# A change to a kernel

A Trainium2 kernel in raw Bass. Each change is traced through the code before it is run; then its result is given, and at the end why.

## The inputs

From the reference program:

~~~python
D_MODEL = 1024
BATCH = 1
SEQ = 256
DEPTH = 2
DEC_BATCH = 8
DEC_SEQ = 1
PAST_LEN = 2048
PAGE_SIZE = 128
N_RET_LAYERS = (DEPTH + 1) // 2
N_HG_LAYERS = DEPTH // 2
RET_HEADS = 4
RET_DK = D_MODEL // RET_HEADS
RET_DV = 2 * D_MODEL // RET_HEADS
RET_QK = RET_HEADS * RET_DK
RET_V = RET_HEADS * RET_DV
HG_EXPAND = 128
HG_HEADS = D_MODEL // HG_EXPAND
HG_DK = HG_EXPAND
HG_DV = D_MODEL // HG_HEADS
HG_W = HG_HEADS * HG_DK
D_FF = 2816
N_EXPERTS = 8
TOP_K = 2
D_FF_EXPERT = 3584
CHUNK = 64
ROPE_THETA = 10000.0
NORM_EPS = 1e-6
GN_EPS = 1e-5
kernel_name = "retnet_hgrn2_hybrid_moe_step"
F32 = jnp.float32
_drawn_inputs = setup_inputs
def setup_inputs(seed: int = 0) -> dict:
    key = jax.random.key(seed)
    ks = jax.random.split(key, 24)
    nrm = lambda k, shape, s: jax.random.normal(k, shape, F32) * s
    d = D_MODEL
    return {
        "x_prompt": nrm(ks[0], (BATCH, SEQ, d), 1.0),
        "x_sample": nrm(ks[1], (DEC_BATCH, DEC_SEQ, d), 1.0),
        "state_retention": nrm(ks[2], (N_RET_LAYERS, DEC_BATCH, RET_HEADS, RET_DK, RET_DV), 0.1),
        "state_hgrn": nrm(ks[3], (N_HG_LAYERS, DEC_BATCH, HG_HEADS, HG_DK, HG_DV), 0.5),
        "norm_mix_g": 1.0 + nrm(ks[4], (DEPTH, d), 0.02),
        "norm_ffn_g": 1.0 + nrm(ks[5], (DEPTH, d), 0.02),
        "final_norm_g": 1.0 + nrm(ks[6], (d,), 0.02),
        "ret_w_in": nrm(ks[7], (N_RET_LAYERS, d, 2 * RET_QK + 2 * RET_V), d ** -0.5),
        "ret_gn_g": 1.0 + nrm(ks[8], (N_RET_LAYERS, RET_V), 0.02),
        "ret_w_out": nrm(ks[9], (N_RET_LAYERS, RET_V, d), RET_V ** -0.5),
        "hg_w_in": nrm(ks[10], (N_HG_LAYERS, d, 4 * HG_W), d ** -0.5),
        "hg_lb_param": 1.0 + nrm(ks[11], (DEPTH, HG_W), 0.1),
        "hg_norm_g": 1.0 + nrm(ks[12], (N_HG_LAYERS, HG_HEADS * HG_DV), 0.02),
        "hg_w_out": nrm(ks[13], (N_HG_LAYERS, HG_HEADS * HG_DV, d), (HG_HEADS * HG_DV) ** -0.5),
        "ffn_w_gate": nrm(ks[14], (N_RET_LAYERS, d, D_FF), d ** -0.5),
        "ffn_w_up": nrm(ks[15], (N_RET_LAYERS, d, D_FF), d ** -0.5),
        "ffn_w_down": nrm(ks[16], (N_RET_LAYERS, D_FF, d), D_FF ** -0.5),
        "moe_router": nrm(ks[17], (N_HG_LAYERS, d, N_EXPERTS), d ** -0.5),
        "moe_w_gate": nrm(ks[18], (N_HG_LAYERS, N_EXPERTS, d, D_FF_EXPERT), d ** -0.5),
        "moe_w_up": nrm(ks[19], (N_HG_LAYERS, N_EXPERTS, d, D_FF_EXPERT), d ** -0.5),
        "moe_w_down": nrm(ks[20], (N_HG_LAYERS, N_EXPERTS, D_FF_EXPERT, d), D_FF_EXPERT ** -0.5),
    }
def setup_inputs(seed=0):
    import zlib
    import numpy as np
    out = dict(_drawn_inputs(seed))
    spreads = {}
    factors = {}
    for name, (base, spread) in spreads.items():
        noise = np.random.default_rng([zlib.crc32(name.encode()), seed]).standard_normal(out[name].shape)
        drawn = base * np.exp(spread * noise) if base else spread * noise
        out[name] = __import__('jax').numpy.asarray(drawn.astype(out[name].dtype))
    for name, factor in factors.items():
        out[name] = (out[name] * factor).astype(out[name].dtype)
    return out
~~~

## The kernel

This version passes the check below. Parts that the changes do not touch are left out, as marked.

~~~python
from contextlib import ExitStack
import numpy as np
import concourse.bass as bass
from concourse import mybir
ALU = mybir.AluOpType
ACT = mybir.ActivationFunctionType
F32 = mybir.dt.float32
F32R = mybir.dt.float32r
I32 = mybir.dt.int32
U32 = mybir.dt.uint32
AX = mybir.AxisListType
P = 128
D = 1024
# ... lines 14 to 22 left out
NE, FE = 8, 3584
C = 96
ROUNDS = -(-NT // C)
YROWS = -(-(ROUNDS * NE + 2) * C // P) * P
# ... lines 27 to 31 left out
HI_SLOT = 4
MOE_SLOT = (0, 3, 5, 6, 1, 2, 4, RING)
MRING = len(MOE_SLOT)
FPL = 4
# ... lines 36 to 41 stand in the diff
EXPERT = tuple((kind, h, z) for h in range(2) for kind in ("g", "u") for z in range(4)) + \
    tuple(("d", h, z) for h in range(2) for z in range(4))
EP = len(EXPERT)
GROUP_PIECES = 4
CONST = {}
_at = 0
for _n, _w in (("ident", P), ("mean_d", P), ("eps", 2),
               ("cos", NT), ("sin", NT), ("dmask", RH * 256), ("dout", 2 * RH), ("osel", NS), ("room", 96), ("ones", P), ("col_gn", 64), ("col_hg", 64), ("hsel", NS), ("work", 4 * NT),
               ("ltri", P), ("slot", C), ("exp8", 8), ("valid", 3), ("row_room", NP_), ("lvl", 7 * P), ("place", 1)):
# ... lines 51 to 54 left out
def constants():
# ... lines 56 to 94 left out
    put("slot", np.broadcast_to(np.arange(1, C + 1), (P, C)).astype(f))
    put("exp8", np.broadcast_to(np.arange(8), (P, 8)).astype(f))
    va = np.ones((P, 3), f)
    va[NS:, 2] = 0
    put("valid", va)
# ... lines 100 to 107 left out
GAMMA = [float(np.float32(1.0 - 2.0 ** (-5 - h))) for h in range(RH)]
# ... lines 109 to 136 left out
    order = []
    add = order.append
# ... lines 139 to 239 left out
def hybrid_step(nc, ins, outs):
    FILL, BANKS = fills()
    with ExitStack() as ctx:
        def sb(name, shape, dt=F32, scope=ctx):
            return scope.enter_context(nc.sbuf_tensor(name, shape, dt))
        def sem(name):
            return ctx.enter_context(nc.semaphore(name))
# ... lines 247 to 251 left out
            ring = sb("ring", [P, RING * PIECE], scope=mixers)
# ... lines 253 to 280 left out
        earena = sb("expert_arena", [P, 9776])
        ps = ctx.enter_context(nc.psum_tensor("ps", [P, 8, 512], F32))
        def piece(s):
            return ring[:, s * PIECE:(s + 1) * PIECE]
        def cc(name):
            a, b = CONST[name]
            return cst[:, a:b]
        ident, ones = cc("ident"), cc("ones")
        cos, sin = cc("cos"), cc("sin")
        dmask = cc("dmask").rearrange("p (h t) -> p h t", h=RH)
        dout = cc("dout").rearrange("p (s h) -> p s h", s=2)
        col_gn = cc("col_gn").rearrange("p (h m) -> p h m", h=2)
        col_hg = cc("col_hg").rearrange("p (h m) -> p h m", h=2)
        hsel = cc("hsel")
        lvl = cc("lvl").bitcast(I32).rearrange("p (l m) -> p l m", l=7)
        eps_n, eps_g = cc("eps")[:, 0:1], cc("eps")[:, 1:2]
        def part(tensor, a, *shape):
            n = int(np.prod(shape))
            v = tensor[:, a:a + n]
            if len(shape) == 2:
                return v.rearrange("p (a b) -> p a b", a=shape[0])
            if len(shape) == 3:
                return v.rearrange("p (a b c) -> p a b c", a=shape[0], b=shape[1])
            return v
# ... lines 305 to 322 left out
        o_sq = cc("work").rearrange("p (e t) -> p e t", e=4)
# ... lines 324 to 370 left out
        x_tok = part(earena, 0, 3, D)
        h_tok = part(earena, 3072, 3, D)
        gsel = part(earena, 6144, 3, C)
        act_g = part(earena, 6432, TG, GW)
        first_rows = part(earena, 6432, TG, 256)
        y_out = part(cst, CONST["ones"][0], TG, 512)
# ... lines 377 to 383 stand in the diff
        squares_at = [h_tok[:, 0, :], xe_mem[:, 0:D], hide_mem[:, 0:D]]
        RB = frees_at
        reff = part(earena, RB, 3)
        rstd_tok = part(earena, RB + 4, 3)
        sq_tok = part(earena, RB + 34, 2, 3)
        std_tok = part(earena, RB + 40, 3)
        sq_bias = part(earena, RB + 44, 3)
        top2 = part(earena, RB + 8, 3, 2)
        wsum = part(earena, RB + 16, 3)
        wab = part(earena, RB + 20, 2, 3)
        row_g = part(earena, RB + 370, 2, 3)
        last_row = part(earena, RB + 376, 2)
        in_last = part(earena, RB + 380, 2, 3)
        w_last = part(earena, RB + 388, 2, 3)
        w_early = part(earena, RB + 394, 2, 3)
        at_last = part(earena, RB + 400, 2, 3)
        w_slot = part(earena, RB + 408, 3)
        pos_slot = part(earena, RB + 412, 3)
        last_visit = earena[:, RB + 416:RB + 417].bitcast(I32)
        marks = part(earena, RB + 418, 32)
        last_sel = part(sel_mem, 0, TG, NT)
# ... lines 405 to 411 stand in the diff
        ixf = part(earena, RB + 160, 3, 8)
        oab = part(earena, RB + 184, 2, 3, 8)
        mm_ = part(earena, RB + 232, 3, 8)
        r1 = part(earena, RB + 288, 2, 3, 8)
        va = part(earena, RB + 336, 2, 3)
# ... lines 417 to 422 stand in the diff
        ya = part(ring, MOE_SLOT[0] * PIECE, 3, D)
        yb = part(ring, MOE_SLOT[1] * PIECE, 3, D)
        yf = x_tok
        y_scr = nc.dram_tensor("y_scr", (YROWS, D), F32)
# ... lines 427 to 491 left out
        route_ok = sem("rounds_ready")
        rows_ok = sem("output_rows_ready")
        sel_ok = sem("selection_ready")
        x_scattered = sem("x_rows_scattered")
        x_row_in = sem("expert_x_rows_in")
        xe_ok = sem("expert_x_ready")
        gate_ok = sem("expert_silu_ready")
        mult_ok = sem("expert_hidden_multiplied")
        turn_ok = sem("expert_hidden_ready")
        y_half_ok = sem("expert_y_half_copied")
        w_used = sem("expert_weights_used")
        y_ok = sem("expert_y_ready")
        y_store = sem("expert_y_stored")
        zero_ok = sem("zeros_ready")
# ... lines 506 to 511 stand in the diff
        last_y_full = sem("last_y_group_full")
        last_hi_ok = sem("last_y_high")
        last_lo_ok = sem("last_y_low")
# ... lines 515 to 520 left out
        def bank(name, parts=P):
            return ps[0:parts, FILL[name][0], :]
# ... lines 523 to 525 left out
        def frees(ins, name):
            ins.then_inc(bank_free[FILL[name][0]], 1)
# ... lines 528 to 530 left out
        rwi = ins["ret_w_in"][0].rearrange("(k p) n -> p k n", p=P)
        rwo = ins["ret_w_out"][0].rearrange("(k p) n -> p k n", p=P)
        fwg = ins["ffn_w_gate"][0].rearrange("(k p) n -> p k n", p=P)
        fwu = ins["ffn_w_up"][0].rearrange("(k p) n -> p k n", p=P)
        fwd = ins["ffn_w_down"][0].rearrange("(k p) n -> p k n", p=P)
        hwi = ins["hg_w_in"][0].rearrange("(k p) n -> p k n", p=P)
        hwo = ins["hg_w_out"][0].rearrange("(k p) n -> p k n", p=P)
# ... lines 538 to 620 left out
        moe_g = ins["moe_w_gate"][0].rearrange("e (p k) n -> p e k n", p=P)
        moe_u = ins["moe_w_up"][0].rearrange("e (p k) n -> p e k n", p=P)
# ... lines 623 to 625 left out
        def moe_blocks(kind, z):
            return 2 if kind != "d" else min(4, HB - 4 * z)
        def moe_source(e, kind, h, z):
            if kind == "d":
                rows = ins["moe_w_down"][0][bass.ds(e, 1), HALF * h:HALF * h + HALF, :]
                return rows.rearrange("e (p j) n -> p e (j n)", p=P)[:, :, PIECE * z:PIECE * z + D * moe_blocks(kind, z)]
            w = moe_g if kind == "g" else moe_u
            return w[:, bass.ds(e, 1), 2 * z:2 * z + 2, HALF * h:HALF * h + HALF]
# ... lines 634 to 637 left out
        def moe_bank(e, group):
            return 3 * ((e + group) % 2)
        X_AT = 12
        POS_BANK = 6
        last_bank = (0, 6, 2)
        ret_in = ins["state_retention"][0].rearrange("b h (k p) e -> b h p k e", p=P)
        ret_out = outs["ret_s"][0].rearrange("b h (k p) e -> b h p k e", p=P)
        ret_pout = outs["ret_p"][0, 0].rearrange("h (k p) e -> h p k e", p=P)
        hg_in = ins["state_hgrn"][0].rearrange("b h d e -> h d b e")
# ... lines 647 to 652 left out
        def _(sp):
            for t in range(2):
                sp.dma_start(x_in[:, t, :], ins["x_prompt"][0, P * t:P * t + P, :]).then_inc(x_arrived[t], 16)
            for n, (name, loads) in enumerate(dense):
                if n >= DRING:
                    consumed(sp, LAST_BLOCK[dense[n - DRING][0]])
                for j, (src, k, w) in enumerate(loads):
                    dst = piece(n % DRING)[:, j * k * w:(j + 1) * k * w].rearrange("p (k n) -> p k n", k=k)
                    if n + j == 0:
                        for a in range(2):
                            sp.dma_start(dst[:, :, P * a:P * a + P], src[:, :, P * a:P * a + P]).then_inc(first_arrived[a], 16)
                    else:
                        sp.dma_start(dst, src).then_inc(arrived[n % DRING], 16)
                a, b = CONST["dmask"][0], NCONST
                if n == 0:
                    sp.dma_start(cst[:, FIRST:a], ins["consts"][:, FIRST:a]).then_inc(s_rot, 16)
                if n == 2:
                    sp.dma_start(cst[:, a:b], ins["consts"][:, a:b]).then_inc(s_c2, 16)
            def reused(e, t):
                prev = t - MRING
                if prev < 0:
                    e, prev = e - 1, prev + EP
                sp.wait_ge(w_used, e * EP + (prev + 2))
            def load_piece(e, t):
# ... lines 677 to 683 stand in the diff
                    load_rows(2)
                if t < MRING and MOE_SLOT[t] == HI_SLOT + 1:
                    sp.wait_ge(hs_store, 16)
                    filled(sp, ("lv", 7, 3))
                elif t < MRING and MOE_SLOT[t] == HI_SLOT + 2:
                    filled(sp, ("hs", 1))
                    for j in range(2):
                        sp.wait_ge(hu_out[j], 16 * len(range(j, HH, HUNITS)))
                elif t < MRING and MOE_SLOT[t] < RING:
                    filled(sp, LAST_READ[MOE_SLOT[t]])
                    if MOE_SLOT[t] == N_SLOT:
                        sp.wait_ge(hu_out[2], 16 * len(range(2, HH, HUNITS)))
                elif t < MRING:
                    filled(sp, ("tok", 2, 1))
# ... lines 698 to 718 stand in the diff
            sp.dma_start(marks[0:1, 0:16], ins["consts"][0:1, 0:16]).then_inc(w_seen, 16)
            sp.wait_ge(y_store, last * 32 + 64)
            sp.dma_start(marks[0:1, 16:32], ins["consts"][0:1, 0:16]).then_inc(w_seen, 16)
            for t in range(3):
                sp.wait_ge(fin_ok, t + 1)
                if t < 2:
                    sp.dma_start(outs["y_p"][0, P * t:P * t + P, :], yf[:, t, :]).then_inc(out_done, 16)
                else:
                    sp.dma_start(outs["y_s"].rearrange("b s d -> (b s) d"), yf[0:NS, 2, :]).then_inc(out_done, 16)
        @block.gpsimd
        def _(pool):
# ... lines 730 to 765 left out
            by_tile = y_scr[:, :].rearrange("(t p) d -> p t d", p=P)
# ... lines 767 to 775 left out
            pool.dma_start(w_rt, ins["moe_router"][0].rearrange("(k p) e -> p k e", p=P)).then_inc(rt_in, 16)
            pool.dma_start(gfin, ins["final_norm_g"].partition_broadcast(P)).then_inc(rows_in, 16)
            freed(pool, ("lv", 4, 3))
            pool.dma_start(g_row, ins["norm_ffn_g"][1].partition_broadcast(P)).then_inc(rows_in, 16)
            filled(pool, ("hvar", 0))
            for c in range(4):
                pool.dma_start(g_group[32 * c:32 * c + 32, 0, :],
                               ins["norm_ffn_g"][1][256 * c:256 * c + 256].partition_broadcast(32)).then_inc(rows_in, 16)
# ... lines 784 to 786 left out
            pool.wait_ge(rows_ok, 1)
            pool.wait_ge(xe_ok, 1)
            for t in range(3):
                m = P if t < 2 else NS
                for w in range(2):
                    pool.indirect_dma_start(y_scr[:, :], bass.IndirectOffsetOnAxis(ap=rowi[0:m, w, t:t + 1], axis=0),
                                            h_tok[0:m, t, :], None).then_inc(x_scattered, 16)
            pool.wait_ge(w_seen, 32)
            for t in (2, 0, 1):
                m = P if t < 2 else NS
                for w, dst in enumerate((ya, yb)):
                    pool.indirect_dma_start(dst[0:m, t, :], None, y_scr[:, :],
                                            bass.IndirectOffsetOnAxis(ap=rowi[0:m, w, t:t + 1], axis=0))\
                        .then_inc(ya_in[t], 16)
        @block.scalar
        def _(act):
            A = nc.scalar
            steps = [0]
            def link(i):
                steps[0] += 1
                i.then_inc(act_step, 1)
                act.wait_ge(act_step, steps[0])
            act.dma_start(cst[:, 0:FIRST], ins["consts"][:, 0:FIRST]).then_inc(s_c, 16)
            act.dma_start(vrow_mix, ins["norm_mix_g"].rearrange("l (k p) -> (l k) p", p=P)).then_inc(s_mix, 16)
            act.dma_start(x_in[0:NS, 2, :], ins["x_sample"].rearrange("b s d -> (b s) d")).then_inc(x_arrived[2], 16)
            for src, r, n in ((ins["norm_ffn_g"].rearrange("l (k p) -> (l k) p", p=P), VEC["ffn"], 16),
# ... lines 813 to 827 left out
            def high_part(n):
# ... lines 829 to 834 left out
                A.copy(block_hi(n), block_raw(n)).then_inc(fw_hi_ok, 1)
# ... lines 836 to 850 left out
            def head_high(h):
                A.copy(o_hi[:, 4 * h:4 * h + 4, :], oT[:, 4 * h:4 * h + 4, :]).then_inc(o_hi_ok, 1)
# ... lines 853 to 873 left out
            for t in range(8 * RH + 16):
# ... lines 875 to 882 left out
                else:
                    ahead(("g", j))
                    freed(act, ("g", j))
                    A.activation(gT[:, j, :], gT[:, j, :], ACT.Silu).then_inc(g_silu, 1)
# ... lines 887 to 951 left out
            for n in range(F0, F1):
# ... lines 953 to 959 left out
                if kind == "fg":
                    freed(act, ("fg", i))
                    A.activation(sg[:, i % 2, :], sg[:, i % 2, :], ACT.Silu).then_inc(gs_ok, 1)
                if kind == "fu":
                    act.wait_ge(hid_full, i + 1)
                    A.copy(hid_hi[:, i, :], hid[:, i % 2, :]).then_inc(hid_hi_ok, 1)
# ... lines 966 to 980 left out
            def take(p):
# ... lines 982 to 992 left out
                if 5 <= p < HG_CROSS:
                    m = 1 << (p - 1)
                    freed(act, ("lv", 4, 3))
                    for j in range(4):
                        filled(act, ("lv", p, j))
                        for z in range(0, P, 2 * m):
                            i = A.copy(att[z:z + m, 2 * j:2 * j + 2, :, z + m:z + 2 * m].rearrange("p h a t -> p (h a) t"),
# ... lines 1000 to 1002 left out
            for h in range(HH):
                ahead(("hq", h))
                freed(act, ("hq", h))
                A.activation(hq[:, h, :], hq[:, h, :], ACT.Silu).then_inc(q_ok, 1)
            for t in range(16):
# ... lines 1008 to 1010 left out
                if 1 <= t <= 9:
                    filled(act, ("itr", t - 1))
                    o = bank(("itr", t - 1))
                    if t <= 8:
                        d = A.copy(i_tok[:, :, P * t - P:P * t], o[:, 0:256].rearrange("p (a e) -> p a e", a=2))
                    if t >= 2:
                        d = A.copy(s_rows[:, t - 2, :], o[:, 256:384])
                    frees(d, ("itr", t - 1))
                if t == 11:
                    for j in range(2):
                        filled(act, ("srow", j))
                        frees(A.copy(oH[:, 4 * j:4 * j + 4, NP_:NT].rearrange("p h (r c) -> p h c r", c=4),
                                     bank(("srow", j)).rearrange("p (h c r) -> p h c r", h=4, c=4)[:, :, :, 0:2]), ("srow", j))
                ahead((kind, i))
                if kind == "hg":
                    freed(act, (kind, i))
                    A.activation(hgt[:, i, :], hgt[:, i, :], ACT.Silu).then_inc(hgate_ok, 1)
# ... lines 1028 to 1033 left out
                if t == 12:
                    for j in range(4):
                        filled(act, ("ho", j))
                        frees(A.copy(oH[:, 2 * j:2 * j + 2, 0:NP_], bank(("ho", j)).rearrange("p (a t) -> p a t", a=2)),
# ... lines 1038 to 1044 left out
                if t == 13:
                    for j in range(2):
                        filled(act, ("hs", j))
                        frees(A.copy(hs_out[:, 4 * j:4 * j + 4, :], bank(("hs", j)).rearrange("p (a t) -> p a t", a=4)),
# ... lines 1049 to 1054 left out
                    A.activation(table_mark[:, 0:1], eps_n, ACT.Silu)
            for h in range(HH):
                freed(act, ("hrs", h))
                A.copy(oH_hi[:, h, :], oH[:, h, :]).then_inc(o_hi_ok, 1)
# ... lines 1059 to 1065 left out
            def x_rows(q):
                for t in range(3):
                    m = P if t < 2 else NS
                    frees(A.copy(x_tok[0:m, t, 512 * q:512 * q + 512], bank(("tok", t, q), m)), ("tok", t, q))
# ... lines 1070 to 1087 left out
            act.wait_ge(route_ok, 1)
            rounds = act.value_load(nri[0:1, 0:1], min_val=1, max_val=ROUNDS)
            act.sem_inc(y_store, 32)
            with act.Fori(0, rounds) as r:
                for e in range(NE):
# ... lines 1093 to 1114 stand in the diff
            for t in range(3):
                m = P if t < 2 else NS
                act.wait_ge(fin_in, t + 1)
                A.activation(squares_at[t][0:m], yf[0:m, t, :], ACT.Square, accum_out=fsum[0:m, t:t + 1]).then_inc(fin_sq, 1)
# ... lines 1119 to 1129 left out
        def _(dve):
            V = nc.vector
            steps = [0]
            def link(i):
                steps[0] += 1
                i.then_inc(dve_step, 1)
                dve.wait_ge(dve_step, steps[0])
# ... lines 1137 to 1150 left out
            def bounds():
                link(V.tensor_tensor(lbt[:, 0, :], a0, a1, ALU.max))
                link(V.tensor_tensor(lbt[:, 1, :], a0, lbt[:, 0, :], ALU.subtract))
                V.tensor_tensor(lbt[:, 2, :], a1, lbt[:, 0, :], ALU.subtract).then_inc(lb_in, 1)
            def bounds_of_exponentials():
                dve.wait_ge(lb_exp, 1)
                link(V.tensor_tensor(lbt[:, 3, :], lbt[:, 1, :], lbt[:, 2, :], ALU.add))
                link(V.reciprocal(lbt[:, 4, :], lbt[:, 3, :]))
                link(V.tensor_tensor(lbt[:, 1, :], lbt[:, 1, :], lbt[:, 4, :], ALU.mult))
                link(V.tensor_tensor(lbt[:, 2, :], lbt[:, 2, :], lbt[:, 4, :], ALU.mult))
                link(V.tensor_tensor(lbt[:, 5, :], lbt[:, 1, :], lbt[:, 2, :], ALU.add))
                link(V.tensor_tensor(lbt[:, 6, :], lbt[:, 5, :], lbt[:, 1, :], ALU.subtract))
                link(V.tensor_scalar(lbt[:, 7, :], lbt[:, 6, :], -1.0, 1.0, ALU.mult, ALU.add))
            def gain_low(n, hi, lo, k):
                dve.wait_ge(h_hi_ok, 8 * n + k + 1)
                V.scalar_tensor_tensor(out=lo[:, k, :], in0=xT[:, k, :], scalar=vec[:, GAIN[n] + k:GAIN[n] + k + 1],
                                       in1=hi[:, k, :].bitcast(F32), op0=ALU.mult, op1=ALU.subtract).then_inc(h_ready, 1)
            def row_scale(n):
                freed(dve, ("ms", n))
                link(V.reciprocal(rstd[:, :], std[:, :]))
# ... lines 1171 to 1173 left out
            def low_part(n):
                dve.wait_ge(fw_hi_ok, n + 1)
                V.tensor_tensor(block_lo(n), block_raw(n), block_hi(n).bitcast(F32), ALU.subtract).then_inc(fw_lo_ok, 1)
# ... lines 1177 to 1190 left out
            def rotate(a):
# ... lines 1192 to 1203 left out
                V.tensor_tensor(dst[:, t, :], rot[:, 0, :], rot[:, 1, :], ALU.subtract)
# ... lines 1205 to 1258 left out
            def head_low(h):
                dve.wait_ge(o_hi_ok, h + 1)
                V.tensor_tensor(o_lo[:, 4 * h:4 * h + 4, :], o_head(h), o_hi[:, 4 * h:4 * h + 4, :].bitcast(F32),
                                ALU.subtract).then_inc(o_ok, 1)
# ... lines 1263 to 1483 left out
            for t in range(16):
# ... lines 1485 to 1506 left out
                if t >= 13:
# ... lines 1508 to 1510 left out
                    if t == 15:
                        link(i)
# ... lines 1513 to 1515 left out
            for h in range(HH):
                dve.wait_ge(o_hi_ok, RH + h + 1)
                V.tensor_tensor(oH_lo[:, h, :], oH[:, h, :], oH_hi[:, h, :].bitcast(F32), ALU.subtract).then_inc(o_ok, 1)
# ... lines 1519 to 1524 left out
            V.memset(ixf, 0.0)
# ... lines 1526 to 1542 left out
            link(i)
# ... lines 1544 to 1548 left out
            V.tensor_copy(ixf[:, 0:2, :], ix[:, 0:2, :])
            link(V.tensor_copy(ixf[0:NS, 2, :], ix[0:NS, 2, :]))
            experts = cc("exp8").unsqueeze(1).to_broadcast([P, 3, 8])
            for w in range(2):
                i = V.tensor_tensor(oab[:, w], experts, ixf[:, :, w:w + 1].to_broadcast([P, 3, 8]), ALU.is_equal)
# ... lines 1554 to 1560 stand in the diff
            dve.wait_ge(mask_ok, 1)
            rk = bank(("rk", 0))[:, 0:32].rearrange("p (a e) -> p a e", a=4)
            link(V.scalar_tensor_tensor(out=reff, in0=rk[:, 0:3, 0], scalar=1.0, in1=mm_[:, :, 0], op0=ALU.add, op1=ALU.mult))
            for t in range(3):
                m = P if t < 2 else NS
                i = V.tensor_scalar(gsel[0:m, t, :], cc("slot")[0:m], reff[0:m, t:t + 1], rstd_tok[0:m, t:t + 1],
# ... lines 1567 to 1588 stand in the diff
                V.scalar_tensor_tensor(out=h_tok[0:m, t, :], in0=x_tok[0:m, t, :], scalar=rstd_tok[0:m, t:t + 1],
                                       in1=g_row[0:m, :], op0=ALU.mult, op1=ALU.mult).then_inc(h_tok_ok, 1)
            def turn_rows(rows, t0=0, t1=TG):
# ... lines 1592 to 1597 stand in the diff
                frees(V.tensor_tensor(first_rows[:, t0:t1], bank(("first", q))[:, 0:256 * (t1 - t0)].rearrange("p (t n) -> p t n", n=256),
                                      g_group.to_broadcast([P, t1 - t0, 256]), ALU.mult), ("first", q))
# ... lines 1600 to 1607 stand in the diff
            V.reciprocal(wsum, wsum)
            link(V.tensor_scalar(last_row[:, 1:2], last_row[:, 0:1], float(NE * C), None, ALU.mult))
            V.tensor_tensor(wab, top2.rearrange("p t w -> p w t"), wsum.unsqueeze(1).to_broadcast([P, 2, 3]), ALU.mult)
            V.tensor_scalar(in_last, row_g, last_row[:, 1:2], None, ALU.is_ge)
            link(V.tensor_scalar(at_last, row_g, last_row[:, 1:2], 1.0, ALU.subtract, ALU.add))
            V.tensor_tensor(w_last, wab, in_last, ALU.mult)
            link(V.tensor_tensor(at_last, at_last, in_last, ALU.mult))
            V.tensor_tensor(w_early, wab, w_last, ALU.subtract)
            V.tensor_tensor(w_slot, w_last[:, 0, :], w_last[:, 1, :], ALU.add)
            link(V.tensor_tensor(pos_slot, at_last[:, 0, :], at_last[:, 1, :], ALU.add))
            V.tensor_copy(pos_wide, pos_slot.unsqueeze(2).to_broadcast([P, 3, P])).then_inc(last_pos_ok, 1)
            dve.wait_ge(route_ok, 1)
            rounds = dve.value_load(nri[0:1, 0:1], min_val=1, max_val=ROUNDS)
# ... lines 1621 to 1648 stand in the diff
                m = P if t < 2 else NS
                dve.wait_ge(ya_in[t], 32)
                for w, y in enumerate((ya, yb)):
                    link(V.scalar_tensor_tensor(out=yf[0:m, t, :], in0=y[0:m, t, :], scalar=w_early[0:m, w, t:t + 1],
                                                in1=yf[0:m, t, :], op0=ALU.mult, op1=ALU.add))
            def late(t):
                m = P if t < 2 else NS
                dve.wait_ge(last_full, t + 1)
                V.scalar_tensor_tensor(out=yf[0:m, t, :].rearrange("p (a n) -> p a n", a=2),
                                       in0=ps[0:m, last_bank[t]:last_bank[t] + 2, :], scalar=w_slot[0:m, t:t + 1],
                                       in1=yf[0:m, t, :].rearrange("p (a n) -> p a n", a=2),
                                       op0=ALU.mult, op1=ALU.add).then_inc(fin_in, 1)
            def final(t):
                m = P if t < 2 else NS
                dve.wait_ge(fin_std, t + 1)
                link(V.reciprocal(frs[0:m, t:t + 1], fsum[0:m, t:t + 1]))
                V.scalar_tensor_tensor(out=yf[0:m, t, :], in0=yf[0:m, t, :], scalar=frs[0:m, t:t + 1],
# ... lines 1666 to 1672 stand in the diff
            for t in range(3):
                late(t)
            for t in range(3):
                final(t)
        @block.tensor
        def _(pe):
# ... lines 1679 to 1682 left out
            def close(ins, name):
                ins.then_inc(bank_full[FILL[name][0]], 1)
# ... lines 1685 to 1697 left out
            for _ in range(2):
                mm(ps[:, 3, :], ring[:, spare:spare + P], ring[:, spare:spare + 512])
# ... lines 1700 to 1713 left out
            for n in (512, 256):
                mm(ps[:, 3, 0:n], ring[:, spare:spare + P], ring[:, spare:spare + n])
            def mean_square_part(n, k):
# ... lines 1717 to 1720 left out
                i = mm(bank(("ms", n))[:, 0:NT], cc("mean_d"), sq_at[n][:, k, :], k == 0, k == KD - 1)
# ... lines 1722 to 1733 left out
            def mean_square_parts(n):
                claim(("mp", n))
                for k in range(KD):
# ... lines 1737 to 1739 left out
                    i = mm(ps[32 * c:32 * c + 32, FILL[("mp", n)][0], 0:NT], col_gn[:, 0, :], sq_at[n][:, k, :],
# ... lines 1741 to 1746 left out
            def product(n, x_hi, x_lo, ready=None, between=None):
# ... lines 1748 to 1752 left out
                for k in range(k0, k1):
# ... lines 1754 to 1757 left out
                    mm(o, block_hi(n)[:, k - k0, :], x_lo(kk) if x_lo is hid_lo else x_lo[:, kk, :], False, False)
# ... lines 1759 to 2051 left out
            def head_squares():
                claim(("hvar", 0))
                for h in range(HH):
                    pe.wait_ge(sq_ok, RH + 1 + h // 4)
                    c = h % 4
                    i = mm(ps[32 * c:32 * c + 32, FILL[("hvar", 0)][0], 0:NT], col_hg[:, h // 4, :], osq[:, h, :], h < 4, h >= 4)
# ... lines 2058 to 2110 left out
            claim(("rk", 0))
            rk = bank(("rk", 0))[:, 0:32].rearrange("p (a e) -> p a e", a=4)
            for s in range(2):
                mm(rk[:, s + 1:4, :], ones, mm_[:, s:s + 1, :].to_broadcast([P, 3 - s, 8]), s == 0, False)
            for s in range(3):
                m = P if s < 2 else NS
                mm(rk[:, s, :], cc("ltri")[0:m, :], mm_[0:m, s, :], False, False)
            close(mm(rk[:, 3, :], ones[0:NS, :], mm_[0:NS, 2, :], False, True), ("rk", 0))
            keep_busy(("hw", 5), 512, 128)
            pe.wait_ge(sel_ok, 1)
            for t in range(TG):
# ... lines 2122 to 2131 left out
            freed(pe, ("rk", 0))
            pe.sem_inc(w_used, 1)
            keep_busy(("hw", 5), 512, 384)
            pe.wait_ge(route_ok, 1)
            rounds = pe.value_load(nri[0:1, 0:1], min_val=1, max_val=ROUNDS)
            pe.wait_ge(last_ok, 1)
            last = pe.value_load(last_visit[0:1, 0:1], min_val=NE - 1, max_val=ROUNDS * NE - 1)
            pe.sem_inc(last_y_full, 1)
            with pe.Fori(0, rounds) as r:
                for e in range(NE):
                    n = r * NE + e
                    def rows_times(t, kind, h, z):
# ... lines 2144 to 2170 stand in the diff
                                    i = mm(ps[32 * c:32 * c + 32, b + g, :], hide[h][:, a, 32 * g:32 * g + 32], w,
                                           h == 0 and k == 0, h == 1 and k == HB - 2)
                        return i
                    for t, (kind, h, z) in enumerate(EXPERT):
                        if z == 0:
                            if (kind, h) == ("g", 0):
                                pe.wait_ge(xe_ok, n + 1)
                                pe.wait_ge(mult_ok, n * 2 + 1)
                            elif (kind, h) == ("u", 0):
                                pe.wait_ge(y_ok, n * 2 + 2)
                            elif (kind, h) == ("g", 1):
                                pe.wait_ge(gate_ok, n * 2 + 1)
                            elif (kind, h) == ("u", 1):
                                pe.wait_ge(mult_ok, n * 2 + 2)
                            else:
                                pe.wait_ge(gate_ok, n * 2 + 2)
                                pe.wait_ge(turn_ok, n * 2 + (h + 2))
                        pe.wait_ge(moe_arrived[t % MRING], n * (16 * (EP // MRING)) + 16 * (t // MRING + 1))
                        if e == NE - 1 and t == EP - 1:
                            i = last_hidden_by_group(t, z)
                        else:
                            i = hidden_times(t, h, z) if kind == "d" else rows_times(t, kind, h, z)
# ... lines 2193 to 2206 stand in the diff
                pe.wait_ge(last_hi_ok if y is y_hi else last_lo_ok, t + 1)
# ... lines 2208 to 2225 stand in the diff
          "ret_w_in", "ret_gn_g", "ret_w_out", "hg_w_in", "hg_lb_param", "hg_norm_g", "hg_w_out", "ffn_w_gate",
          "ffn_w_up", "ffn_w_down", "moe_router", "moe_w_gate", "moe_w_up", "moe_w_down"]
OUTPUTS = [("y_p", (1, NP_, D)), ("y_s", (NS, 1, D)), ("ret_p", (1, 1, RH, RDK, RDV)),
           ("ret_s", (1, NS, RH, RDK, RDV)), ("hg_p", (1, 1, HH, P, P)), ("hg_s", (1, NS, HH, P, P))]
def kernel(**inputs):
# ... lines 2231 to 2234 left out
    arrays["consts"] = constants()
    ins = {n: nc.dram_tensor("in_" + n, a.shape, mybir.dt.from_np(a.dtype), kind="ExternalInput").ap()
           for n, a in arrays.items()}
    outs = {n: nc.dram_tensor("out_" + n, s, F32, kind="ExternalOutput").ap() for n, s in OUTPUTS}
    hybrid_step(nc, ins, outs)
    r = run_bass_kernel_spmd(nc, [{"in_" + n: a for n, a in arrays.items()}], core_ids=[0])
    return tuple(r.results[0]["out_" + n] for n, _ in OUTPUTS)
~~~

## The check

Each version is built for the chip and then run in the instruction-level simulator with its race detector on. The run must end, and the outputs must be finite and agree with the reference within bounds. A version can fail by a data race, a semaphore race, a deadlock, NaN or inf, wrong values, a read of memory that it has not written, or a refusal by the build. The simulator fills memory that was never written with NaN and refuses most reads of bytes that still belong to an earlier tile. The race detector takes semaphore waits and drains, with what follows from them, as order. Queue order serves between TensorE's matmuls and transposes, except in the row-tile case below; on another engine it does not order a compute instruction's write after an earlier compute instruction's read, whatever the distance. It also counts as data races, when nothing orders them, two engines on one PSUM bank and 32-partition quadrant, reads included; two matmuls from different row tiles of one tiling mode into one bank and quadrant; and two Pool instructions in which different Q7 cores both read or both write the same 16 partitions, the cores being counted from each operand's start partition. A wait on an engine's compute instruction covers its earlier compute instructions. Most reads of SBUF or PSUM bytes last written under another tensor's name are refused, padding included.

## Change 1, to the kernel above

~~~diff
--- before.py
+++ after.py
@@ -36,6 +36,9 @@
 UNITS = 6
 ZERO_PARTS = 10
 TG = C // 32
+C_LAST = 64
+GROUPS = [TG] * (NE - 1) + [C_LAST // 32]
+TL = GROUPS[NE - 1]
 HALF = FE // 2
 GW = HALF // 4
 HB = HALF // P
@@ -377,7 +380,7 @@
         g_row = cst[:, CONST["lvl"][0] - 128:CONST["lvl"][1]]
         frees_at = 9264
         gfin = cst[:, CONST["dmask"][0]:CONST["dmask"][1]]
-        x_row = g_row[0:C]
+        x_row = g_row
         xe = part(xe_mem, 0, KD, C)
         g_group = part(hide_mem, 384, 1, 256)
         hide = [part(hide_mem, h * HB * C, HB, C) for h in range(2)]
@@ -405,7 +408,7 @@
         pos_wide = part(earena, 7776, 3, P)
         y_hi = part(ring_lo[MOE_SLOT[2]], 0, TG, 512)
         y_lo = part(ring_lo[MOE_SLOT[2]], TG * 512, TG, 512)
-        rounds_f = part(earena, RB + 28, 3)
+        rounds_f = part(earena, RB + 26, 5)
         nri = earena[:, RB + 32:RB + 33].bitcast(I32)
         m8 = part(earena, RB + 112, 3, 8)
         ix = earena[:, RB + 136:RB + 160].bitcast(U32).rearrange("p (a b) -> p a b", a=3)
@@ -417,6 +420,11 @@
         vt = part(earena, RB + 344, 2, 3)
         rowf = part(earena, RB + 352, 2, 3)
         rowi = earena[:, RB + 360:RB + 366].bitcast(U32).rearrange("p (a b) -> p a b", a=2)
+        counts = part(earena, RB + 452, 8)
+        visit_8 = part(earena, RB + 460, 8)
+        visit_of = part(earena, RB + 500, 2, 3)
+        to_last = part(earena, RB + 506, 2)
+        visit_expert = earena[:, RB + 470:RB + 478].bitcast(I32)
         red3 = part(earena, RB + 484, 3)
         fsum = part(earena, RB + 488, 3)
         frs = part(earena, RB + 492, 3)
@@ -506,6 +514,7 @@
         zero_stored = sem("zeros_stored")
         w_seen = sem("last_places_free")
         last_ok = sem("last_visit_known")
+        order_ok = sem("order_of_experts_ready")
         last_pos_ok = sem("last_positions_ready")
         last_pos_full = sem("last_positions_spread")
         last_sel_ok = sem("last_selection_ready")
@@ -677,7 +686,7 @@
                 kind, h, z = EXPERT[t]
                 sp.dma_start(moe_dest(kind, t, z), moe_source(e, kind, h, z)).then_inc(moe_arrived[t % MRING], 16)
             def load_rows(i):
-                sp.dma_start(x_row, y_scr[bass.ds(i * C, C), :]).then_inc(x_row_in, 16)
+                sp.dma_start(x_row, y_scr[bass.ds(i * C, P), :]).then_inc(x_row_in, 16)
             for t in range(EP):
                 if t == X_AT:
                     sp.wait_ge(x_scattered, 96)
@@ -698,21 +707,28 @@
                 else:
                     reused(0, t)
                 load_piece(0, t)
-            def expert(e, i):
+            def expert_of(v):
+                return sp.value_load(visit_expert[0:1, v:v + 1], min_val=0, max_val=NE - 1)
+            def visit(v, i):
+                e = expert_of(v)
                 for t in range(EP):
-                    if t == X_AT:
+                    if t == X_AT and v < NE - 1:
                         sp.wait_ge(xe_ok, i + 1)
                         load_rows(i + 2)
                     reused(i, t)
                     load_piece(e, t)
-            with sp.Fori(1, NE) as e:
-                expert(e, e)
+            sp.wait_ge(order_ok, 1)
+            for v in range(1, NE):
+                visit(v, v)
             sp.wait_ge(route_ok, 1)
             rounds = sp.value_load(nri[0:1, 0:1], min_val=1, max_val=ROUNDS)
             with sp.If(rounds > 1):
                 with sp.Fori(1, rounds) as r:
-                    with sp.Fori(0, NE) as e:
-                        expert(e, r * NE + e)
+                    sp.wait_ge(xe_ok, r * NE)
+                    load_rows(r * NE + 1)
+                    for v in range(NE):
+                        visit(v, r * NE + v)
+            sp.dma_start(marks[0:1, 0:16], ins["consts"][0:1, 0:16]).then_inc(x_row_in, 16)
             sp.wait_ge(last_ok, 1)
             last = sp.value_load(last_visit[0:1, 0:1], min_val=NE - 1, max_val=ROUNDS * NE - 1)
             sp.wait_ge(w_used, last * EP + (2 * MRING + 3))
@@ -1093,22 +1109,22 @@
                     i = r * NE + e
                     act.wait_ge(w_used, i * EP + 1)
                     act.wait_ge(y_store, i * 32 + 32)
-                    b = moe_bank(e - 1, 4)
+                    b, m = moe_bank(e - 1, 4), GROUPS[e - 1]
                     for q in range(2):
-                        A.copy(y_out[64 * q:64 * q + 32], ps[64 * q + 32:64 * q + 64, b:b + TG, :]).then_inc(y_half_ok, 1)
+                        A.copy(y_out[64 * q:64 * q + 32, 0:m], ps[64 * q + 32:64 * q + 64, b:b + m, :]).then_inc(y_half_ok, 1)
                     act.wait_ge(y_ok, i * 2 + 2)
-                    rows = y_scr[bass.ds(i * C, C), :].rearrange("(t s) n -> s t n", t=TG)
+                    rows = y_scr[bass.ds(i * C, 32 * m), :].rearrange("(t s) n -> s t n", t=m)
                     for q in range(2):
-                        act.dma_start(rows[:, :, 512 * q:512 * q + 512], y_out[64 * q:64 * q + 32]).then_inc(y_store, 16)
+                        act.dma_start(rows[:, :, 512 * q:512 * q + 512], y_out[64 * q:64 * q + 32, 0:m]).then_inc(y_store, 16)
                     for h in range(2):
                         act.wait_ge(w_used, i * EP + (2 * GROUP_PIECES * h + GROUP_PIECES + 1))
                         act.wait_ge(turn_ok, i * 2 + (h + 1))
-                        b = moe_bank(e, 2 * h)
-                        A.activation(act_g, ps[:, b:b + TG, 0:GW], ACT.Silu).then_inc(gate_ok, 1)
+                        b, m = moe_bank(e, 2 * h), GROUPS[e]
+                        A.activation(act_g[:, 0:m], ps[:, b:b + m, 0:GW], ACT.Silu).then_inc(gate_ok, 1)
             A.activation(red3[:, 0:1], eps_n, ACT.Sqrt)
-            for t in range(TG):
-                if t < TG - 1:
-                    act.wait_ge(last_y_full, rounds * (TG - 1) + t)
+            for t in range(TL):
+                if t < TL - 1:
+                    act.wait_ge(last_y_full, rounds * (TL - 1) + (t + 3 - TL))
                 else:
                     act.wait_ge(w_used, rounds * (NE * EP) + 1)
                 A.copy(y_hi[:, t, :], ps[:, moe_bank(NE - 1, 4) + t, :]).then_inc(last_hi_ok, 1)
@@ -1554,7 +1570,6 @@
             link(i)
             V.tensor_tensor(mm_[:, 0:2, :], oab[:, 0, 0:2, :], oab[:, 1, 0:2, :], ALU.add)
             V.tensor_tensor(mm_[0:NS, 2, :], oab[0:NS, 0, 2, :], oab[0:NS, 1, 2, :], ALU.add).then_inc(mask_ok, 1)
-            V.tensor_scalar(rowf, ixf[:, :, 0:2].rearrange("p t w -> p w t"), float(C), float(C), ALU.mult, ALU.add)
             dve.wait_ge(std_tok_ok, 3)
             V.reciprocal(rstd_tok, std_tok)
             filled(dve, ("rk", 0))
@@ -1567,22 +1582,45 @@
                                     ALU.is_equal, ALU.mult)
             i.then_inc(sel_ok, 1)
             V.tensor_tensor(r1, rk[:, 0:3, :].unsqueeze(1).to_broadcast([P, 2, 3, 8]), oab, ALU.mult)
-            frees(V.reduce_max(rounds_f[:, 0:1], rk[:, 3, :], AX.X), ("rk", 0))
+            V.reduce_max(rounds_f[:, 0:1], rk[:, 3, :], AX.X)
+            V.tensor_reduce(rounds_f[:, 3:4], rk[:, 3, 1:NE], AX.X, ALU.min)
+            frees(V.tensor_copy(counts, rk[:, 3, :]), ("rk", 0))
             freed(dve, ("rk", 0))
             V.tensor_scalar(rounds_f[:, 1:2], rounds_f[:, 0:1], float(C), 1.0, ALU.is_gt, ALU.add)
             V.tensor_scalar(rounds_f[:, 2:3], rounds_f[:, 0:1], float(2 * C), None, ALU.is_gt)
+            V.tensor_scalar(rounds_f[:, 4:5], rounds_f[:, 3:4], float(C_LAST), 1.0, ALU.is_gt, ALU.add)
             link(V.reduce_sum(va, r1, AX.X))
-            V.tensor_tensor(nri, rounds_f[:, 1:2], rounds_f[:, 2:3], ALU.add).then_inc(route_ok, 1)
+            V.scalar_tensor_tensor(out=nri, in0=rounds_f[:, 1:2], scalar=rounds_f[:, 4:5], in1=rounds_f[:, 2:3],
+                                   op0=ALU.max, op1=ALU.add).then_inc(route_ok, 1)
             for signal in (mult_ok, turn_ok, last_sel_ok):
                 dve.sem_inc(signal, 1)
             V.tensor_tensor(top2, m8[:, :, 0:2], m8[:, :, 0:1].to_broadcast([P, 3, 2]), ALU.subtract).then_inc(e_in, 1)
-            V.tensor_scalar(vt, va, float(C), None, ALU.is_ge)
-            link(V.tensor_tensor(rowf, rowf, va, ALU.add))
-            link(V.scalar_tensor_tensor(out=vt, in0=va, scalar=float(2 * C), in1=vt, op0=ALU.is_ge, op1=ALU.add))
-            V.scalar_tensor_tensor(out=rowi, in0=vt, scalar=float((NE - 1) * C), in1=rowf, op0=ALU.mult, op1=ALU.add)\
-                .then_inc(rows_ok, 1)
-            link(V.tensor_tensor(last_row[:, 0:1], rounds_f[:, 1:2], rounds_f[:, 2:3], ALU.add))
+            link(V.scalar_tensor_tensor(out=last_row[:, 0:1], in0=rounds_f[:, 1:2], scalar=rounds_f[:, 4:5],
+                                        in1=rounds_f[:, 2:3], op0=ALU.max, op1=ALU.add))
             V.tensor_scalar(last_visit, last_row[:, 0:1], float(NE), -1.0, ALU.mult, ALU.add).then_inc(last_ok, 1)
+            def swapped(out, e, scratch_):
+                V.tensor_scalar(scratch_, e, float(NE - 1), None, ALU.is_equal)
+                link(V.tensor_scalar(to_last[:, 1:2], to_last[:, 0:1], -1.0, float(NE - 1), ALU.mult, ALU.add))
+                link(V.scalar_tensor_tensor(out=scratch_, in0=e, scalar=to_last[:, 0:1], in1=scratch_,
+                                            op0=ALU.is_equal, op1=ALU.subtract))
+                return V.scalar_tensor_tensor(out=out, in0=scratch_, scalar=to_last[:, 1:2], in1=e,
+                                              op0=ALU.mult, op1=ALU.add)
+            def order_of_visits():
+                link(V.scalar_tensor_tensor(out=visit_8, in0=counts, scalar=rounds_f[:, 3:4], in1=cc("exp8"),
+                                            op0=ALU.is_equal, op1=ALU.mult))
+                link(V.reduce_max(to_last[:, 0:1], visit_8, AX.X))
+                swapped(visit_expert, cc("exp8"), visit_8).then_inc(order_ok, 1)
+            def rows_of_tokens():
+                link(swapped(visit_of, ixf[:, :, 0:2].rearrange("p t w -> p w t"), vt))
+                V.tensor_scalar(rowf, visit_of, float(C), float(C), ALU.mult, ALU.add)
+                link(V.tensor_scalar(visit_of, visit_of, float(NE - 1), float(C - C_LAST), ALU.is_equal, ALU.mult))
+                V.tensor_tensor(rowf, rowf, va, ALU.add)
+                V.tensor_scalar(vt, va, float(2 * C), None, ALU.is_ge)
+                link(V.tensor_tensor(va, va, visit_of, ALU.add))
+                link(V.scalar_tensor_tensor(out=vt, in0=va, scalar=float(C), in1=vt, op0=ALU.is_ge, op1=ALU.add))
+                link(V.scalar_tensor_tensor(out=vt, in0=visit_of, scalar=float((NE - 1) * C), in1=vt,
+                                            op0=ALU.add, op1=ALU.mult))
+                V.tensor_tensor(rowi, rowf, vt, ALU.add).then_inc(rows_ok, 1)
             def normed_rows(t):
                 m = P if t < 2 else NS
                 freed(dve, ("tok", t, 1))
@@ -1592,6 +1630,7 @@
                 return V.transpose(xe.rearrange("p k (t s) -> p t k s", t=TG)[:, t0:t1],
                                    rows[:, t0:t1].rearrange("p t (f b) -> p t b f", b=KD))
             dve.wait_ge(rows_in, 96)
+            order_of_visits()
             for q in range(2):
                 t0, t1 = 2 * q, min(2 * q + 2, TG)
                 filled(dve, ("first", q))
@@ -1600,8 +1639,10 @@
                 freed(dve, ("first", q))
                 i = turn_rows(first_rows, t0, t1)
             i.then_inc(xe_ok, 1)
+            rows_of_tokens()
             for t in range(3):
                 normed_rows(t)
+            dve.wait_ge(rows_ok, 1)
             V.tensor_copy(row_g, rowi)
             dve.wait_ge(e_ok, 1)
             link(V.tensor_tensor(wsum, top2[:, :, 0], top2[:, :, 1], ALU.add))
@@ -1621,28 +1662,29 @@
             with dve.Fori(0, rounds) as r:
                 for e in range(NE):
                     i = r * NE + e
-                    b = moe_bank(e - 1, 4)
+                    b, m = moe_bank(e - 1, 4), GROUPS[e - 1]
                     for q in range(2):
                         z = slice(64 * q, 64 * q + 32)
                         dve.wait_ge(y_half_ok, i * 2 + (q + 1))
-                        V.tensor_tensor(y_out[z], ps[z, b:b + TG, :], y_out[z], ALU.add).then_inc(y_ok, 1)
+                        V.tensor_tensor(y_out[z, 0:m], ps[z, b:b + m, :], y_out[z, 0:m], ALU.add).then_inc(y_ok, 1)
+                    m = GROUPS[e]
                     for h in range(2):
                         b = moe_bank(e, 2 * h + 1)
                         dve.wait_ge(gate_ok, i * 2 + (h + 1))
                         dve.wait_ge(w_used, i * EP + (2 * GROUP_PIECES * (h + 1) + 1))
-                        V.tensor_tensor(act_g, act_g, ps[:, b:b + TG, 0:GW], ALU.mult).then_inc(mult_ok, 1)
+                        V.tensor_tensor(act_g[:, 0:m], act_g[:, 0:m], ps[:, b:b + m, 0:GW], ALU.mult).then_inc(mult_ok, 1)
                         dve.wait_ge(mult_ok, i * 2 + (h + 2))
-                        V.transpose(hide[h].rearrange("p k (t s) -> p t k s", t=TG),
-                                    act_g.rearrange("p t (f b) -> p t b f", b=HB)).then_inc(turn_ok, 1)
+                        V.transpose(hide[h].rearrange("p k (t s) -> p t k s", t=TG)[:, 0:m],
+                                    act_g.rearrange("p t (f b) -> p t b f", b=HB)[:, 0:m]).then_inc(turn_ok, 1)
                     dve.wait_ge(x_row_in, i * 16 + 16)
-                    for t in range(TG):
+                    for t in range(GROUPS[(e + 1) % NE]):
                         for c in range(4):
                             j = V.transpose(xe[32 * c:32 * c + 32, :, 32 * t:32 * t + 32],
                                             x_row[32 * t:32 * t + 32, 256 * c:256 * c + 256].rearrange("p (f b) -> p b f", b=KD))
                     j.then_inc(xe_ok, 1)
                     if e == 0:
                         dve.wait_ge(last_pos_full, r + 1)
-                        for t in range(TG):
+                        for t in range(TL):
                             V.tensor_scalar(last_sel[:, t, :], ps[:, POS_BANK, 0:NT], 32.0 * t, cc("place"),
                                             ALU.subtract, ALU.is_equal).then_inc(last_sel_ok, 1)
             def early(t):
@@ -1666,7 +1708,7 @@
                                        in1=gfin[0:m, :], op0=ALU.mult, op1=ALU.mult).then_inc(fin_ok, 1)
             for t in (2, 0, 1):
                 early(t)
-            for t in range(TG):
+            for t in range(TL):
                 dve.wait_ge(last_hi_ok, t + 1)
                 V.tensor_tensor(y_lo[:, t, :], ps[:, moe_bank(NE - 1, 4) + t, :], y_hi[:, t, :].bitcast(F32), ALU.subtract)\
                     .then_inc(last_lo_ok, 1)
@@ -2144,27 +2186,27 @@
                         b = moe_bank(e, 2 * h + (kind == "u"))
                         for k in range(2 * z, 2 * z + 2):
                             w = moe_piece(t)[:, HALF * (k % 2):HALF * (k % 2) + HALF]
-                            for g in range(TG):
+                            for g in range(GROUPS[e]):
                                 for c in range(4):
                                     i = mm(ps[32 * c:32 * c + 32, b + g, 0:GW], xe[:, k, 32 * g:32 * g + 32],
                                            w[:, GW * c:GW * c + GW], k == 0, k == KD - 1)
                         return i
                     def last_hidden_by_group(t, z):
                         b = moe_bank(e, 4)
-                        for g in range(TG):
+                        for g in range(TL):
                             for k in range(4 * z, 4 * z + moe_blocks("d", z), 2):
                                 for c in range(4):
                                     a = k + c % 2
                                     w = moe_piece(t)[:, D * (a % 4) + 512 * (c // 2):D * (a % 4) + 512 * (c // 2) + 512]
                                     i = mm(ps[32 * c:32 * c + 32, b + g, :], hide[1][:, a, 32 * g:32 * g + 32], w,
                                            False, k == HB - 2)
-                            if g < TG - 1:
+                            if g < TL - 1:
                                 i.then_inc(last_y_full, 1)
                         return i
                     def hidden_times(t, h, z):
                         b = moe_bank(e, 4)
                         for k in range(4 * z, 4 * z + moe_blocks("d", z), 2):
-                            for g in range(TG):
+                            for g in range(GROUPS[e]):
                                 for c in range(4):
                                     a = k + c % 2
                                     w = moe_piece(t)[:, D * (a % 4) + 512 * (c // 2):D * (a % 4) + 512 * (c // 2) + 512]
@@ -2193,14 +2235,14 @@
                         i.then_inc(w_used, 1)
                         if e == 0 and t == 2 * GROUP_PIECES - 1:
                             pe.wait_ge(last_pos_ok, 1)
-                            pe.wait_ge(last_sel_ok, r * TG + 1)
+                            pe.wait_ge(last_sel_ok, r * TL + 1)
                             for s in range(3):
                                 m = P if s < 2 else NS
                                 i = mm(ps[:, POS_BANK, P * s:P * s + m], pos_wide[0:m, s, :], ident[0:m, 0:m])
                             i.then_inc(last_pos_full, 1)
             pe.wait_ge(mult_ok, last * 2 + 3)
             mm(ps[0:32, last_bank[2], 0:1], ident[:, 0:32], ident[:, 0:1])
-            pe.wait_ge(last_sel_ok, rounds * TG + 1)
+            pe.wait_ge(last_sel_ok, rounds * TL + 1)
             mm(ps[0:32, last_bank[2], 0:1], ident[:, 0:32], ident[:, 0:1])
             def select(s, t, y):
                 m = P if s < 2 else NS
@@ -2208,18 +2250,18 @@
                 for q in range(2):
                     z = slice(64 * q, 64 * q + 64)
                     i = mm(ps[0:m, last_bank[s] + q, :], last_sel[z, t, P * s:P * s + m], y[z, t, :],
-                           y is y_hi and t == 0, y is y_lo and t == TG - 1)
-                if y is y_lo and t == TG - 1:
+                           y is y_hi and t == 0, y is y_lo and t == TL - 1)
+                if y is y_lo and t == TL - 1:
                     i.then_inc(last_full, 1)
-            for t in range(TG - 1):
+            for t in range(TL - 1):
                 select(0, t, y_hi)
                 select(0, t, y_lo)
-            select(0, 2, y_hi)
+            select(0, TL - 1, y_hi)
             select(1, 0, y_hi)
-            select(0, 2, y_lo)
+            select(0, TL - 1, y_lo)
             select(1, 0, y_lo)
             for s in (1, 2):
-                for t in range(s % 2, TG):
+                for t in range(s % 2, TL):
                     select(s, t, y_hi)
                     select(s, t, y_lo)
 INPUTS = ["x_prompt", "x_sample", "state_retention", "state_hgrn", "norm_mix_g", "norm_ffn_g", "final_norm_g",
~~~

### Trace

**Step 1. The hunks in order.**
- Constants: `C_LAST = 64`, `GROUPS = [3]*7 + [2]`, `TL = 2`.
- `x_row` grows from 96 to 128 rows of `g_row`.
- `rounds_f` moves to RB+26 with width 5.
- New `counts`, `visit_8`, `visit_of`, `to_last`, `visit_expert` in `earena`.
- New semaphore `order_ok`.
- SP: `load_rows` reads P rows. Visits take their expert from `visit_expert`. The load in the last visit is dropped, one is added per later round, and a `marks` DMA increments `x_row_in`.
- ACT: group counts in copies, stores and Silu; the `last_y_full` wait.
- DVE: a new minimum, the rounds formula, `swapped`, `order_of_visits`, `rows_of_tokens`; group counts in the loop.
- PE: group counts in matmuls, `TL` in the last-visit code.

**Step 2. Space for the new names.** RB is 9264. `wab` ends at RB+25 and `rounds_f` takes RB+26..30, below `nri` at RB+32. `marks` ends at RB+449; `counts` is 452..459, `visit_8` 460..467, `visit_expert` 470..477, `red3` starts at 484, `frs` ends at 494, `visit_of` is 500..505 and `to_last` 506..507. The arena ends at RB+512. No printed name overlaps; aliases in omitted lines cannot be judged.

**Step 3. Rounds.** Are `rounds_f` columns 0 and 3 complete before `rounds_f[:, 1:2]` and `[:, 4:5]` read them? The `frees(V.tensor_copy(counts, ...))` follows both reductions, and `freed(dve, ("rk", 0))` waits on it; a wait covers earlier instructions. Columns 1, 2 and 4 are then covered by `link(V.reduce_sum(va, r1, AX.X))`. The argument order of `tensor_reduce` is not settled by the Trainium skill. The count is max(1+(max>96), 1+(min>64)) + (max>192), enough for a last visit of 64 rows per round, since the minimum of seven counts summing to at most 528 is at most 75.

**Step 4. The swap.** With L the chosen expert, `scratch = (e==L) - (e==7)`, and the result is e + scratch*(7-L). For e = L this gives 7, for e = 7 it gives L, for L = 7 nothing changes. In the first call, `visit_8` is overwritten after `link(V.reduce_max(to_last[:, 0:1], visit_8, AX.X))`, so that read is finished. `to_last[:, 1:2]` is written again in the second call, after the last read of it in `swapped(visit_expert, ...)`. Between the two stand `frees(V.tensor_tensor(first_rows...` and `freed(dve, ("first", q))`, which cover the earlier read.

**Step 5. Rows, values.** For v = 7, base 768. Position 64: `visit_of` is 32, va+32 = 96 gives vt = 1, the added amount is 32+672 = 704, row 1536 = 16*96, the first row of visit 15's block. For v = 2, position 96: 288+96+672 = 1056 = 11*96, visit 10's block. The arithmetic is right.

**Step 6. Rows, ordering on VectorE.** The sequence after the first link is:

`V.tensor_scalar(rowf, visit_of, float(C), float(C), ALU.mult, ALU.add)`
`link(V.tensor_scalar(visit_of, visit_of, float(NE - 1), float(C - C_LAST), ALU.is_equal, ALU.mult))`

Is the overwrite of `visit_of` (RB+500..505) ordered after the read by the `rowf` instruction? The first instruction has no increment and no wait after it; the `link` waits only after the second was issued. The check says queue order on an engine other than TensorE does not order a write after an earlier read. Nothing else stands between the two, so this is a write-after-read race on six words.

The same shape appears on `va`: `V.tensor_tensor(rowf, rowf, va, ALU.add)` and `V.tensor_scalar(vt, va, float(2 * C), None, ALU.is_ge)` read it, then `link(V.tensor_tensor(va, va, visit_of, ALU.add))` overwrites it with no wait between. The removed code wrote only `rowf`, `vt` and `rowi` here, never the operand an unlinked neighbour was reading.

**Step 7. `x_row_in` counts.** The first load is `load_rows(2)` for i = 0, then v = 1..6 give i = 1..6: seven loads. With one round, the final `marks` DMA makes eight, meeting `i * 16 + 16` at i = 7. With two, `load_rows(9)` is the eighth, after `xe_ok >= 8`, which the end of i = 6 reaches (1 + 7). Then v = 0..6 add seven and the `marks` DMA one. The counts balance.

**Step 8. The `marks` DMA.** It writes `marks[0:1, 0:16]`; the next DMA, with `w_seen`, writes the same bytes. What orders them? SP waits `last_ok` and `w_used >= last * EP + (2 * MRING + 3)`, that is 19 pieces of the last visit plus the initial one. Those pieces need `turn_ok` and `gate_ok`, while VectorE waits on the last `x_row_in` only after both transposes into `hide`. So no path runs from the first DMA's completion to the second's issue. The DMA page of the Trainium skill says two DMAs through the same engine are not ordered and only the completion semaphore orders them. Two writes of the same 64 bytes are therefore unordered too; whether the detector distinguishes DMAs on one queue here is less certain than step 6.

**Step 9. Remaining counts.** `last_y_full` starts at 1 and gains one per round with `TL` = 2; ACT waits `rounds * 1 + (0 + 3 - 2)` = rounds + 1, reached in the last round. `last_sel_ok` starts at 1 and gains 2 per round, matching `r * TL + 1` and `rounds * TL + 1`. For e = 0, `GROUPS[-1]` is 2, the previous round's last visit, consistent on ACT and VectorE. `load_rows` reads at most to 8*ROUNDS*96 + 128, under `(ROUNDS * NE + 2) * C`. `order_ok` precedes every `value_load` of `visit_expert`. `dve.wait_ge(rows_ok, 1)` guards `row_g`.

**Step 10. Weighing.** Counts, arithmetic and space hold in the printed lines. The unlinked overwrite of `visit_of` occurs on every run in straight-line code, with `va` just after it and the `marks` pair near the end. Values would likely still come out right, so the forecast is a data-race report, first at `visit_of`.

Verdict before the run: it fails with a data race (chance of passing: 6 in 100).

### Result

The version failed with a data race.

~~~text
RaceCondition: Single-core race (core 0)
WRITE(expert_arena) without proper synchronization with prior op WRITE(expert_arena) that updates expert_x_rows_in to 128, but this WRITE only waited on expert_x_rows_in >= 112. Both are SDMA packets (numbered per (queue, engine) ring, over the whole run, in the order their producers registered them): prior is packets on HWDGE queue of SP (qSPDynamicHW) engines 0 (#264 on engine 0); current is packets on HWDGE queue of SP (qSPDynamicHW) engines 0 (#265 on engine 0): same ring (engine 0), but no packet from #264 up to (not including) #265 carries DMB or WB, and a bit on the later packet itself  [cut]
Prior Instruction I-2487 :  SP DMACopy out=[dt.float32@expert_arena_set+9682:[[9776, 1], [1, 16]]] in=[dt.float32@in_consts_set:[[16, 1], [1, 16]]] queue=qSPDynamicHW mode=Copy oob_is_err=True cce_op=AluOpType.bypass single_packet=False ant_dge_precooked=True  update:S[expert_x_rows_in]+=16
Current Instruction I-2504 :  SP DMACopy wait:S[expert_weights_used]>=R[SP_tmp_2501] out=[dt.float32@expert_arena_set+9682:[[9776, 1], [1, 16]]] in=[dt.float32@in_consts_set:[[16, 1], [1, 16]]] queue=qSPDynamicHW mode=Copy oob_is_err=True cce_op=AluOpType.bypass single_packet=False ant_dge_precooked=True  update:S[last_places_free]+=16
~~~

## Trying a fix

Step 8 found this: I-2487, the `marks` DMA raising `expert_x_rows_in` to 128, and I-2504, raising `last_places_free`, both write offset 9682 (RB+418); SP has only 112 covered, and the message is cut after its barrier remark. Separate bytes are one cure. The unlinked overwrites of step 6 are mended too.

~~~diff
--- before.py
+++ after.py
@@ -729,5 +729,5 @@
                     for v in range(NE):
                         visit(v, r * NE + v)
-            sp.dma_start(marks[0:1, 0:16], ins["consts"][0:1, 0:16]).then_inc(x_row_in, 16)
+            sp.dma_start(marks[1:2, 0:16], ins["consts"][0:1, 0:16]).then_inc(x_row_in, 16)
             sp.wait_ge(last_ok, 1)
             last = sp.value_load(last_visit[0:1, 0:1], min_val=NE - 1, max_val=ROUNDS * NE - 1)
@@ -1613,8 +1613,8 @@
             def rows_of_tokens():
                 link(swapped(visit_of, ixf[:, :, 0:2].rearrange("p t w -> p w t"), vt))
-                V.tensor_scalar(rowf, visit_of, float(C), float(C), ALU.mult, ALU.add)
+                link(V.tensor_scalar(rowf, visit_of, float(C), float(C), ALU.mult, ALU.add))
                 link(V.tensor_scalar(visit_of, visit_of, float(NE - 1), float(C - C_LAST), ALU.is_equal, ALU.mult))
                 V.tensor_tensor(rowf, rowf, va, ALU.add)
-                V.tensor_scalar(vt, va, float(2 * C), None, ALU.is_ge)
+                link(V.tensor_scalar(vt, va, float(2 * C), None, ALU.is_ge))
                 link(V.tensor_tensor(va, va, visit_of, ALU.add))
                 link(V.scalar_tensor_tensor(out=vt, in0=va, scalar=float(C), in1=vt, op0=ALU.is_ge, op1=ALU.add))
~~~

The three `marks` DMAs now write disjoint bytes: partition 1 columns 0 to 15, then partition 0 columns 0 to 15 and 16 to 31. No count changes for `x_row_in`, and no arena column is added. The new links wait on VectorE's own earlier instructions in straight-line code, so they cannot close a cycle. The remaining risk is a fault in the last selection that this report hid; its printed counts balance, so a pass is likely. Chance of passing: 86 in 100.

The patched version passed the check.

The run confirms that separate bytes close the reported pair; the patched version was not run on a chip. Moving the dummy DMA to `marks[1:2, 0:16]` cures that fault and gives up no part of the change. "The unlinked overwrites of step 6 are mended too" is false, since the check counts no fault there: the failing run passed those lines without a report. The two links add more order than needed.

## Why change 1 failed

The deciding rule comes from the check: what follows from waits counts as order. As the DMA page of the Trainium skill has it, sharing a ring does not order a write after an earlier write. Before the change, the two `marks` DMAs used separate halves, 0:16 and 16:32. A chip would take no harm from this pair: both copy the same constants, so either order leaves the same bytes, and they count on different semaphores.

The trace in hindsight. The forecast of a data race was right, but the trace put a wrong cause first. Step 8 holds the real pair and ranks it as "less certain"; the message settles that doubt.

Step 6 is false: "this is a write-after-read race on six words". The scatters wait for `rows_ok`, and the loads of `x_row` wait for the scatters, so the failing run had passed the `visit_of` and `va` lines before it reached the `marks` pair, and it reported nothing there. Why the checker accepts them is not shown.

Step 10 is false: "first at `visit_of`"; the report is the `marks` pair.

Step 8 miscounts "19 pieces of the last visit plus the initial one": the threshold is `last * EP + 19` including the initial increment, so 18 pieces. Its conclusion stands.

Step 7's eight increments for one round match the message's 128.

To carry over. When a dummy DMA is added only to raise a semaphore, check its destination against every other DMA to the same scratch bytes, and, where they share bytes, look for a wait on the first one's full count, direct or through another engine's signals, before the second is issued; sharing a queue does not order two writes.
